# A change to a kernel

A Trainium2 kernel in raw Bass. Each change is traced through the code before it is run; then its result is given, and at the end why.

## The inputs

From the reference program:

~~~python
D_MODEL = 1024
BATCH = 1
SEQ = 256
DEPTH = 2
HEAD_DIM = 64
LRU_WIDTH = D_MODEL // 2
LRU_BLOCKS = LRU_WIDTH // HEAD_DIM
SB_HEADS = D_MODEL // 256
FOX_HEADS = D_MODEL // 256
SB_WIDTH = SB_HEADS * HEAD_DIM
FOX_WIDTH = FOX_HEADS * HEAD_DIM
D_MIX = LRU_WIDTH + SB_WIDTH + FOX_WIDTH
CONV_WIDTH = 4
LRU_C = 8.0
D_FF = 2816
Q_BLOCK = 128
N_SUB = 3
EPS = 1e-6
SPLIT_SIZES = (LRU_WIDTH, LRU_WIDTH,
               SB_WIDTH, SB_WIDTH, SB_WIDTH,
               FOX_WIDTH, FOX_WIDTH, FOX_WIDTH,
               FOX_HEADS)
N_IN = sum(SPLIT_SIZES)
SPLIT_POINTS = tuple(int(v) for v in np.cumsum(SPLIT_SIZES)[:-1])
CHUNK = 64
NEG_INF = -1e30
N_MIXERS = 4
GROUP_W = D_MODEL // N_MIXERS
D_MIX_2 = N_MIXERS * GROUP_W
POOL_WINDOWS = (2, 4, 8, 16)
N_POOL_GROUPS = len(POOL_WINDOWS)
POOL_GROUP = GROUP_W // N_POOL_GROUPS
CA_HEADS = GROUP_W // HEAD_DIM
CA_LEFT_CHUNKS = 8
CA_MAX_REL = 256
CA_REL_SIZE = CHUNK + CA_MAX_REL
SA_HEADS = GROUP_W // HEAD_DIM
def setup_inputs(seed=0):
    out = dict(first_inputs(seed))
    for name, value in second_inputs(seed + 1).items():
        if name != "x":
            out[name + "_2"] = value
    return out
def setup_inputs(seed=0):
    import zlib
    import numpy as np
    out = dict(_drawn_inputs(seed))
    spreads = {}
    factors = {'b_rgate': 8.0,
     'b_igate': 8.0,
     'g_mix_2': 3.311,
     'pool_scale_2': 4.66,
     'ca_rel_2': 2.877,
     'mla_g_cq_2': 8.0,
     'mla_g_ckv_2': 7.61,
     'g_group_2': 4.321,
     'g_ffn_2': 4.576}
    for name, (base, spread) in spreads.items():
        noise = np.random.default_rng([zlib.crc32(name.encode()), seed]).standard_normal(out[name].shape)
        drawn = base * np.exp(spread * noise) if base else spread * noise
        out[name] = jnp.asarray(drawn.astype(out[name].dtype))
    for name, factor in factors.items():
        out[name] = (out[name] * factor).astype(out[name].dtype)
    return out
~~~

## The kernel

This version passes the check below. Parts that the changes do not touch are left out, as marked.

~~~python
from contextlib import ExitStack
import numpy as np
import concourse.bass as bass
from concourse import mybir
F32 = mybir.dt.float32
F32R = mybir.dt.float32r
ALU = mybir.AluOpType
ACT = mybir.ActivationFunctionType
AX = mybir.AxisListType
D = 1024
S = 256
KD = 8
# ... lines 13 to 28 left out
    return out, at
CONST_SPEC = [("ident", 128), ("ones", 128), ("eps", 1), ("one", 1), ("bd", 128), ("ntri", 128), ("partner", 96), ("rev", 128), ("cos", 256), ("sin", 256),
              ("cnt", 512), ("causal", 128), ("nones", 128), ("chunk", 256), ("sbpos", 128), ("sb01", 128),
# ... lines 32 to 38 stand in the diff
                 (f"bmod{_l}", 48), (f"g2mix{_l}", 8), (f"gcq{_l}", 2), (f"gckv{_l}", 1),
                 (f"ggroup{_l}", 8), (f"gffn{_l}", 8), (f"wf{_l}", 32)]
VEC, NVEC = columns(VEC_SPEC)
SUBS = [("ffn", 0, 0), ("mix1", 0, 1), ("ffn", 0, 2), ("ffn", 1, 0), ("mix1", 1, 1), ("ffn", 1, 2),
        ("mix2", 0, 0), ("ffn", 0, 1), ("mix2", 1, 0), ("ffn", 1, 1)]
NSUB = len(SUBS)
NTICK = {"ffn": 33, "mix1": 14, "mix2": 14}
FIRST_ADA = 8
# ... lines 47 to 65 left out
def build(nc, A):
    ctx = ExitStack()
    with ctx:
        def sb(name, shape, dtype=F32):
            return ctx.enter_context(nc.sbuf_tensor(name, shape, dtype))
        def sem(name):
            return ctx.enter_context(nc.semaphore(name))
        PS = ctx.enter_context(nc.psum_tensor("PS", [128, 8, 512], F32))
        ring = sb("ring", [128, NSLOT, SLOT])
        X = sb("X", [128, KD, S])
        HH = sb("HH", [128, KD, S + 2], F32R)
        HL = sb("HL", [128, KD, S + 2], F32R)
# ... lines 78 to 81 left out
        SQ = sb("SQ", [128, KD, S])
        CN = sb("CN", [128, NCONST])
        VC = sb("VC", [128, NVEC])
        MOD = sb("MOD", [128, 240])
        AB = sb("AB", [128, 96])
        SM_ = sb("SMALL", [128, 188])
        R = sb("R", [128, S])
        CB = sb("CB", [128, 2, D])
        SCR_N = 22248
        scr_at = nc.sbuf_base
        SCR = sb("SCR", [128, SCR_N])
        AH = nc.alloc_sbuf_tensor_at("AH", [128, NF, S], F32R, offset=scr_at)
        AL = nc.alloc_sbuf_tensor_at("AL", [128, NF, S], F32R, offset=scr_at + 4 * NF * S)
        s_slot = [sem(f"s_slot{i}") for i in range(NSLOT)]
        s_const, s_const_rest, s_vec, s_xload = sem("s_const"), sem("s_const_rest"), sem("s_vec"), sem("s_xload")
# ... lines 97 to 104 stand in the diff
        s_pstep, s_lamr = sem("s_pstep"), sem("s_lamr")
        s_silu, s_glu, s_ah, s_al = sem("s_silu"), sem("s_glu"), sem("s_ah"), sem("s_al")
        s_op, s_x = sem("s_op"), sem("s_x")
        s_lam, s_lame, s_wfa = sem("s_lam"), sem("s_lame"), sem("s_wfa")
        s_prep, s_wfh, s_zero1, s_zero2 = sem("s_prep"), sem("s_wfh"), sem("s_zero1"), sem("s_zero2")
        s_proj = sem("s_proj")
        s_asc, s_amx, s_aex = sem("s_asc"), sem("s_amx"), sem("s_aex")
        s_atr, s_apt, s_apv = sem("s_atr"), sem("s_apt"), sem("s_apv")
        s_gnsq, s_gnss, s_gnr = sem("s_gnsq"), sem("s_gnss"), sem("s_gnr")
        s_gny, s_gnh, s_gnl = sem("s_gny"), sem("s_gnh"), sem("s_gnl")
        s_u, s_gate, s_gelusq, s_gelup, s_sig, s_lrut, s_lrue = (sem("s_" + k) for k in (
            "u", "gate", "gelusq", "gelup", "sig", "lrut", "lrue"))
        s_om, s_mult, s_ylru = sem("s_om"), sem("s_mult"), sem("s_ylru")
        s_wf, s_fabs, s_fln, s_F = sem("s_wf"), sem("s_fabs"), sem("s_fln"), sem("s_F")
        s_fxsq, s_fxss, s_fxr, s_fox = sem("s_fxsq"), sem("s_fxss"), sem("s_fxr"), sem("s_fox")
        s_z, s_zl, s_zs, s_cum, s_ze, s_spv, s_fsel = (sem("s_" + k) for k in ("z", "zl", "zs", "cum", "ze", "spv", "fsel"))
        s_tk, s_relu, s_wsum, s_sel = sem("s_tk"), sem("s_relu"), sem("s_wsum"), sem("s_sel")
        s_savt, s_sav, s_krp, s_gcq, s_msq, s_mss, s_mr, s_rq, s_mn, s_rope, s_qkr = (sem("s_" + k) for k in (
            "savt", "sav", "krp", "gcq", "msq", "mss", "mr", "rq", "mn", "rope", "qkr"))
        s_mq, s_mk, s_mv, s_mkv, s_mlamask, s_zcak = (sem("s_" + k) for k in ("mq", "mk", "mv", "mkv", "mlamask", "zcak"))
        s_t5mm, s_t5c, s_pmix, s_poolmm = (sem("s_" + k) for k in ("t5mm", "t5c", "pmix", "poolmm"))
        s_o, s_oss, s_od, s_ot, s_oh, s_ol = (sem("s_" + k) for k in ("o", "oss", "od", "ot", "oh", "ol"))
        s_op2, s_xp = sem("s_op2"), sem("s_xp")
# ... lines 128 to 130 left out
        def vec(name, i=0, n=1):
            return VC[:, VEC[name] + i:VEC[name] + i + n]
        ident, ones, bd, ntri, partner, rev, causal, nones = (const(n) for n in (
            "ident", "ones", "bd", "ntri", "partner", "rev", "causal", "nones"))
        eps = const("eps")
        one = const("one")
        chunk_of = (const("chunk")[:, 128:256], const("chunk")[:, 0:256])
        def v3(ap, a):
            return ap.rearrange("p (a s) -> p a s", a=a)
        def pair(b):
            return v3(PS[:, b, :], 2)
        units, UNIT0 = [], []
        for n, (kind, l, j) in enumerate(SUBS):
            UNIT0.append(len(units))
            if kind == "mix1":
                units += [(A[f"win{l}"][i], HALF) for i in range(8)] + [(A[f"winv{l}"][i], HALF) for i in range(2)]
                units += [(A[f"wout{l}"][i], HALF) for i in range(4)]
            elif kind == "mix2":
                units += [(A[f"win2_{l}"][i], HALF) for i in range(4)] + [(A[f"win2kv_{l}"], HALF // 2)]
                units += [(A[f"win2_{l}"][i], HALF) for i in (4, 5, 6)] + [(A[f"win2v_{l}"], HALF), (A[f"win2_{l}"][7], HALF)]
                units += [(A[f"wout2_{l}"][i], HALF) for i in range(4)]
            else:
# ... lines 153 to 159 stand in the diff
                    loads.append(("unit", UNIT0[n] + t + 1))
                loads += [("ada", i) for i, j in ada_halves(n, t) if j == 0]
        place = {load: p for p, load in enumerate(loads)}
        def ada_source(i):
            return (f"ada{i // 36}", i % 36) if i < 72 else (f"mod{(i - 72) // 24}", (i - 72) % 24)
# ... lines 165 to 173 left out
            at = 0
        def scr(n):
            a = Scratch.at
# ... lines 177 to 183 stand in the diff
        TT = v3(scr(1024), 4)
        U = v3(scr(1024), 4)
        GT = v3(scr(1024), 4)
# ... lines 187 to 200 left out
        SBS = [v3(scr(768), 2) for _ in range(2)]
# ... lines 202 to 217 left out
        IW = v3(scr(16), 2)
# ... lines 219 to 235 left out
        TCA, TSA = [[v3(scr(1024), 4), v3(scr(512), 4)] for _ in range(2)]
        SW2 = scr(1792)
        PSR = scr(256)
# ... lines 239 to 251 stand in the diff
            n = 128 * (t + 1)
            return P2_SM[a % 2][:, 0:4 * n].rearrange("p (h k) -> p h k", h=4)
# ... lines 254 to 260 left out
        def ends_in(n, u):
            kt = depth_of(n)
# ... lines 263 to 283 left out
        def turn_banks(n):
            return 2 if SUBS[n][0] == "mix1" else 1
# ... lines 286 to 292 stand in the diff
        @block.sync
# ... lines 294 to 305 stand in the diff
                    name, j = ada_source(i)
                    e.dma_start(ring[:, p % NSLOT, :], A[name][j]).then_inc(s_slot[p % NSLOT], 16)
# ... lines 308 to 318 stand in the diff
        @block.gpsimd
        def _(e):
            def toeplitz(dst, table, landed_sem):
                for c in range(4):
                    a, kt = 64 * (c % 2), c // 2
                    q0 = 64 * c - 128 * kt
                    src = bass.AP(tensor=table.tensor, offset=table.offset, ap=[[1, 64], [320, 4], [1, 256 - 64 * c]])
                    e.dma_start(dst[kt][a:a + 64, :, q0:], src).then_inc(landed_sem, 16)
            for buf in (FQ, FK, SBK, LX[:, :, 0:3]):
                e.memset(buf, 0.0).then_inc(s_zero1, 1)
            e.wait_ge(s_zero1, 2)
            for rows in (FQ[64:68, :, :], FK[96:100, :, :]):
# ... lines 331 to 339 stand in the diff
                count = 0
                def step(ins):
                    nonlocal count
                    count += 1
                    ins.then_inc(s_pstep, 1)
                    e.wait_ge(s_pstep, count)
                def ts(out, a, c1, c2, op0, op1=None):
                    return e.tensor_scalar(out, a, c1, c2, op0) if op1 is None else e.tensor_scalar(out, a, c1, c2, op0, op1)
# ... lines 348 to 356 left out
                step(e.tensor_tensor(p_, p_, z, ALU.add))
                for l in range(2):
                    ts(spl[:, 8 * l:8 * l + 4], p_[:, 4 * l:4 * l + 4], 8.0, None, ALU.mult)
                    ts(spl[:, 8 * l + 4:8 * l + 8], p_[:, 4 * l:4 * l + 4], -8.0, None, ALU.mult)
                    last = ts(SM_[:, 156 + l:157 + l], vec(f"gqk{l}"), 0.125, None, ALU.mult)
                last.then_inc(s_prep, 1)
# ... lines 363 to 369 stand in the diff
                    e.wait_ge(s_xn, 8 * n + 1)
                if kind == "mix1":
                    e.dma_start(SW1[:, :], A[f"gates{l}"]).then_inc(s_gates, 16)
                if kind == "mix2":
                    e.dma_start(SW2[:, 0:1536], A[f"mla{l}"]).then_inc(s_mlaw, 16)
                    e.dma_start(SW2[:, 1536:1792], A[f"poolw{l}"]).then_inc(s_poolw, 16)
                    row = A[f"pscale{l}"]
                    e.dma_start(PSR, bass.AP(tensor=row.tensor, offset=row.offset, ap=[[0, 128], [1, 256]])).then_inc(s_poolw, 16)
# ... lines 378 to 382 left out
                if n == 5:
# ... lines 384 to 388 left out
                    for i, buf in enumerate((QH, KH)):
                        e.dma_start(buf[96:99, :, :].rearrange("p a s -> p (a s)"), A["mlamask"][i]).then_inc(s_mlamask, 16)
                    e.wait_ge(s_t5c, 1)
# ... lines 392 to 408 stand in the diff
                for k in range(KD):
                    if first:
                        e.wait_ge(s_hh, 8 * n + k + 1)
                    mm(out, wh[:, k, :], HH[:, k, 0:S], start=k == 0, stop=False)
                    if not first:
                        mm(out, wh[:, k, :], HL[:, k, 0:S], start=False, stop=False)
                e.wait_ge(s_lo, i + 1)
                for k in range(KD):
                    last = mm(out, wl[:, k, :], HH[:, k, 0:S], start=False, stop=k == KD - 1 and not first)
                if first:
                    for k in range(KD):
                        e.wait_ge(s_hl, 8 * n + k + 1)
# ... lines 421 to 431 stand in the diff
                wh, wl = (v3(w, KD) for w in half_of(i))
                out = PS[:, b, 0:S + 2]
                if p == 0:
                    e.wait_ge(s_x, 8 * n - 3)
                e.wait_ge(s_hi, i + 1)
                if p == 3:
                    e.wait_ge(s_lo, i + 1)
                    for k in range(KD):
                        mm(out, wh[:, k, :], HH[:, k, :], start=k == 0, stop=False)
                        mm(out, wh[:, k, :], HL[:, k, :], start=False, stop=False)
                        mm(out, wl[:, k, :], HH[:, k, :], start=False, stop=k == KD - 1).then_inc(s_free if k < KD - 1 else s_half, 1)
# ... lines 443 to 460 left out
            def columns(n, u, b, freed, between=None):
                if freed:
                    e.wait_ge(s_proj, PROJ0[n] + freed)
# ... lines 464 to 467 left out
            def tokens(n, u, b, freed, between):
                e.wait_ge(s_proj, PROJ0[n] + freed)
# ... lines 470 to 493 left out
            def out_round(n, r, between):
                ks, hr = ROUNDS[SUBS[n][0]][r], down_half(n) + r * len(ROUNDS[SUBS[n][0]][0])
                m8 = 8 * MIX_AT[n]
                for c in range(KD):
# ... lines 498 to 502 left out
                    if r == 1 and c >= 4:
                        e.wait_ge(s_x, 8 * n + c - 3)
                    for j, k in enumerate(ks):
# ... lines 506 to 520 left out
                            last.then_inc(s_half, 1)
                        elif j == len(ks) - 1:
# ... lines 523 to 528 stand in the diff
                banks = (4, 5, 0, 1, 2, 3)
                for i in range(KD * kt):
                    c, k, g = i // kt, i % kt, i % 8
# ... lines 532 to 535 left out
                    if k == 0 and c >= len(banks):
                        e.wait_ge(s_x, 8 * n + c - len(banks) + 1)
# ... lines 538 to 544 left out
                    last = mm(out, wl[:, g, :], xh(k), start=False, stop=k == kt - 1)
                    if g == 7:
# ... lines 547 to 552 stand in the diff
                    if f >= 5:
                        e.wait_ge(s_glu, NF * j + f - 4)
# ... lines 555 to 561 left out
            def mixer1(n):
                l = SUBS[n][1]
                a0, r0, p0, o0 = ATT0[n], TR0[n], PROJ0[n], OUT0[n]
                def gate(i):
                    if i == 0:
                        e.wait_ge(s_gates, 16 * (l + 1))
                        e.wait_ge(s_proj, p0 + 2)
# ... lines 569 to 625 left out
                def stick_sums(p):
                    e.wait_ge(s_zs, 2 * l + p + 1)
                    for h in (2 * p, 2 * p + 1):
                        c, s_ = PS[:, 2 + h, 0:384], SBS[p][:, h % 2, :]
# ... lines 630 to 689 left out
            def mixer2(n):
# ... lines 691 to 831 left out
                e.wait_ge(s_proj, p0 + 4)
# ... lines 833 to 870 left out
                e.wait_ge(s_proj, p0 + 10)
# ... lines 872 to 880 left out
                    4: (lambda: attend(a0 + 5, 1, r0 + 9, o0 + 7, of_ca),),
                    6: (lambda: turned_out(n, o0 + 7),),
# ... lines 883 to 901 stand in the diff
                if kind == "mix1":
                    mixer1(n)
                elif kind == "mix2":
                    mixer2(n)
                else:
                    ffn(n)
# ... lines 908 to 921 stand in the diff
            def step(ins):
                count["step"] += 1
                ins.then_inc(s_astep, 1)
                e.wait_ge(s_astep, count["step"])
            def lnexp():
                e.preload_act_table_set(LNEXP)
            def hi_half(i):
                u = i // 2
                if u >= len(units):
                    return
                w = units[u][1]
                e.wait_ge(*landed(("unit", u)))
                if i >= NSPLIT:
                    e.wait_ge(s_half, i - NSPLIT + 1)
                e.activation(half_of(i)[0], slot_of(("unit", u))[:, w * (i % 2):w * (i % 2) + w], ACT.Copy).then_inc(s_hi, 1)
            def hi(u):
                hi_half(2 * u)
                hi_half(2 * u + 1)
            def gained(m, c):
                e.wait_ge(s_x, 8 * m - 7 + c)
                if c == 0:
                    e.wait_ge(s_ab, m + 1)
                    shift = MOD[:, 24 * m:24 * m + 8].rearrange("p (k o) -> p k o", o=1).to_broadcast([128, KD, 2])
                    e.activation(HH[:, :, S:S + 2], shift, ACT.Copy)
                e.activation(HH[:, c, 0:S], X[:, c, :], ACT.Copy, scale=AB[:, 8 * m + c:8 * m + c + 1]).then_inc(s_yh, 1)
# ... lines 947 to 963 stand in the diff
            def renewed(n, c):
                if c == KD - 1:
                    hi_half(2 * (UNIT0[n + 1] + 1))
                if n + 1 < NSUB:
# ... lines 968 to 973 stand in the diff
                        hi(UNIT0[n] + u + 1)
                    for c in ends_in(n, u - (NTICK[SUBS[n][0]] - depth_of(n) // 2)):
                        renewed(n, c)
            def ffn(n):
                j = FFN_AT[n]
                def rounded(f):
                    e.wait_ge(s_glu, NF * j + f + 1)
                    e.activation(AH[:, f, :], G6[:, 3 + f % 3, :], ACT.Copy).then_inc(s_ah, 1)
                if n > 0:
# ... lines 983 to 986 left out
                    for f in range(2):
                        e.wait_ge(s_early, 2 * (n - 1) + f + 1)
                        e.activation(G6[:, 4 * f, :], G6[:, 4 * f, :], ACT.Silu, bias=SM_[:, 160 + 2 * f:161 + 2 * f],
                                     scale=1.0).then_inc(s_silu, 1)
                for f in range(2 if n > 0 else 0, NF):
                    if n > 0 and f == 2:
                        rounded(0)
                    else:
                        hi(UNIT0[n] + f + 1)
                    if f > 0:
# ... lines 997 to 1002 stand in the diff
                    e.activation(G6[:, f % 3, :], PS[:, up_bank(f), 0:256], ACT.Silu).then_inc(s_silu, 1)
                hi_half(2 * (UNIT0[n] + NF + 1) + 1)
# ... lines 1005 to 1011 left out
            def shifted(n, u, out):
# ... lines 1013 to 1015 left out
                last.then_inc(s_proj, 1)
            def tile_scale(n, o):
# ... lines 1018 to 1021 left out
                e.activation(rs, ss, ACT.Exp, scale=-0.5).then_inc(s_oss, 1)
            def tile_out(n, o):
                at, t = OTILES[SUBS[n][0]][o - OUT0[n]]
                e.wait_ge(s_ot, o + 1)
                for c in range(2):
                    last = e.activation(YH[:, at + c, 128 * t:128 * t + 128], PS[:, turn_bank(n, o), 256 + 128 * c:384 + 128 * c], ACT.Copy,
                                        scale=vec(gains_of(n), at + c))
                last.then_inc(s_oh, 1)
            def mixer1(n):
# ... lines 1031 to 1033 left out
                def projected(u, out, b, scale=1.0):
                    e.wait_ge(s_half, h0 + 2 * u + 2)
                    e.activation(out, pair(b), ACT.Copy, scale=scale).then_inc(s_proj, 1)
                def gate_out(i):
                    e.wait_ge(s_gate, 4 * l + i + 1)
                    for g in range(2):
                        bias = VEC[f"br{l}"] + 4 * g + i
                        last = e.activation(G[:, i, g, :], PS[:, 2 + i, 256 * g:256 * g + 256], ACT.Sigmoid,
                                            bias=VC[:, bias:bias + 1], scale=1.0)
                    last.then_inc(s_sig, 1)
                def stick_logs(p):
# ... lines 1045 to 1048 left out
                    e.activation(l_, l_, ACT.Ln, bias=one, scale=1.0).then_inc(s_zl, 1)
                def stick_weights(p):
                    e.wait_ge(s_cum, 2 * l + p + 1)
                    e.activation(SBL[p], PS[:, 2 + 2 * p:4 + 2 * p, 0:384], ACT.Exp).then_inc(s_ze, 1)
                def exponents(t):
                    p3, s3, st = softmax_of(t), score_bank(n, (2, 4)[t], t), stat[t]
                    e.wait_ge(s_amx, a0 + t + 1)
                    for h in range(4):
                        last = e.activation(p3[:, h, :], s3[:, h, :], ACT.Exp, bias=st[:, h:h + 1], scale=1.0,
                                            accum_out=st[:, 8 + h:9 + h])
# ... lines 1059 to 1149 left out
            def mixer2(n):
# ... lines 1151 to 1169 left out
                def exponents2(a, t, scale, turns):
# ... lines 1171 to 1174 left out
                    for h in range(4):
                        last = e.activation(p3[:, h, :], s3[:, h, :], ACT.Exp, bias=st[:, at + h:at + h + 1], scale=scale,
                                            accum_out=st[:, 8 + h:9 + h])
# ... lines 1178 to 1228 left out
                e.activation(MV, pair(7), ACT.Copy).then_inc(s_mkv, 1)
# ... lines 1230 to 1255 left out
                e.activation(CAK[64:128, 1:4:2, :], src[64:128, :, :], ACT.Copy).then_inc(s_proj, 1)
# ... lines 1257 to 1272 left out
                hi(u0 + 13)
                tile_out(n, o0 + 7)
# ... lines 1275 to 1297 stand in the diff
                if kind == "mix1":
                    mixer1(n)
                elif kind == "mix2":
# ... lines 1301 to 1311 stand in the diff
            def step(ins):
                count["step"] += 1
                ins.then_inc(s_dstep, 1)
                e.wait_ge(s_dstep, count["step"])
            def ts(out, a, s1, s2, op0, op1):
                return e.tensor_scalar(out, a, s1, s2, op0) if s2 is None else e.tensor_scalar(out, a, s1, s2, op0, op1)
            def tt(out, a, b, op):
                return e.tensor_tensor(out, a, b, op)
            def stt(out, a, s, b, op0, op1):
                return e.scalar_tensor_tensor(out=out, in0=a, scalar=s, in1=b, op0=op0, op1=op1)
            def lo_half(i):
# ... lines 1323 to 1328 left out
                tt(wl, slot_of(("unit", u))[:, w * (i % 2):w * (i % 2) + w], wh.bitcast(F32), ALU.subtract).then_inc(s_lo, 1)
            def lo(u):
                lo_half(2 * u)
# ... lines 1332 to 1337 stand in the diff
                ins = e.tensor_tensor_reduce(out=w, in0=w, in1=CB[:, 0 if i < 72 else 1, :], scale=1.0, scalar=bias, op0=ALU.mult, op1=ALU.add,
# ... lines 1339 to 1355 stand in the diff
                    e.wait_ge(s_hh, 8 * m + k + 1)
                    stt(HL[:, k, 0:S], SQ[:, k, :], MOD[:, 24 * m + k:24 * m + k + 1], HH[:, k, 0:S].bitcast(F32), ALU.add,
                        ALU.subtract).then_inc(s_hl, 1)
            def gained(m, c):
                e.wait_ge(s_yh, 8 * m - 7 + c)
                if c == 0:
                    shift = MOD[:, 24 * m:24 * m + 8].rearrange("p (k o) -> p k o", o=1).to_broadcast([128, KD, 2])
                    tt(HL[:, :, S:S + 2], shift, HH[:, :, S:S + 2].bitcast(F32), ALU.subtract)
# ... lines 1364 to 1370 stand in the diff
                tt(out, b[:, :, 0:S], R.rearrange("p (o s) -> p o s", o=1).to_broadcast([128, 2, S]), ALU.mult).then_inc(s_early, 1)
            def gates(n):
                gcol = MOD[:, 24 * n + 16:24 * n + 24]
                e.wait_ge(s_mod, 12 * n + 12)
# ... lines 1375 to 1380 left out
            def residual(n, c):
                e.wait_ge(*summed(n, c))
                banks = (4, 5, 0, 1, 2, 3)
                stt(X[:, c, :], PS[:, banks[c % 6], 0:256], MOD[:, 24 * n + 16 + c:24 * n + 17 + c], X[:, c, :], ALU.mult,
                    ALU.add).then_inc(s_x, 1)
            def down(n):
# ... lines 1387 to 1389 left out
                for t in range(first, NTICK[kind]):
                    if t > NF:
# ... lines 1392 to 1397 stand in the diff
            def ffn(n):
                j = FFN_AT[n]
                def product(f):
                    e.wait_ge(s_silu, NF * j + f + 1)
                    if n > 0 and f < 2:
                        ins = stt(G6[:, 3 + f, :], G6[:, 4 * f + 1, :], SM_[:, 161 + 2 * f:162 + 2 * f], G6[:, 4 * f, :], ALU.add, ALU.mult)
                    else:
                        ins = tt(G6[:, 3 + f % 3, :], PS[:, up_bank(f), 256:512], G6[:, f % 3, :], ALU.mult)
                    ins.then_inc(s_glu, 1)
                def remainder(f):
                    e.wait_ge(s_ah, NF * j + f + 1)
                    tt(AL[:, f, :], G6[:, 3 + f % 3, :], AH[:, f, :].bitcast(F32), ALU.subtract).then_inc(s_al, 1)
# ... lines 1410 to 1432 left out
            def diagonal(n, o):
# ... lines 1434 to 1436 left out
                ts(DG[o % 2], ident, SM_[:, 114 + o % 2:115 + o % 2], None, ALU.mult, None).then_inc(s_od, 1)
# ... lines 1438 to 1449 left out
            def mixer1(n):
# ... lines 1451 to 1484 left out
                def stick_softplus(p):
                    s_ = SBS[p]
# ... lines 1487 to 1588 left out
            def mixer2(n):
# ... lines 1590 to 1593 left out
                def index_sum(t):
# ... lines 1595 to 1598 left out
                    for h in range(8):
                        e.wait_ge(s_relu, 6 * l + (h // 4 + 1 if t == 0 else 3 + h // 2))
                        ins = stt(sc, rl[:, h, :], IW[:, t, h:h + 1], chunk_of[t] if h == 0 else sc, ALU.mult, ALU.add)
# ... lines 1602 to 1640 left out
                def maxima2(a, t, scaled=False):
                    st = stat[a % 2]
                    e.wait_ge(s_asc, a + 1)
                    ins = e.tensor_reduce(st[:, 0:4], score_bank(n, 2, t), AX.X, ALU.max, negate=True)
                    if scaled:
                        step(ins)
                        e.wait_ge(s_rq, l + 1)
                        ins = ts(st[:, 4:8], st[:, 0:4], rq[:, t:t + 1], None, ALU.mult, None)
# ... lines 1649 to 1762 left out
                for c in range(KD):
                    e.wait_ge(*summed2(n, 1, c))
                    stt(X[:, c, :], out_bank2(n, 1, c), MOD[:, 24 * n + 16 + c:24 * n + 17 + c], X[:, c, :], ALU.mult,
                        ALU.add).then_inc(s_x, 1)
# ... lines 1767 to 1794 stand in the diff
                    e.wait_ge(s_const_rest, 16)
                if kind == "mix1":
                    mixer1(n)
                elif kind == "mix2":
                    mixer2(n)
                else:
                    ffn(n)
                if n == 4:
# ... lines 1803 to 1809 stand in the diff
        a = np.asarray(a, np.float32)
        c[0:a.shape[0], CONST[name]:CONST[name] + a.shape[1]] = a
    i = np.arange(128)
    put("ident", np.eye(128))
# ... lines 1814 to 1847 left out
def lay_out(a):
# ... lines 1849 to 1854 left out
    def blocks(w):
        k, m = w.shape
        b = w.reshape(k // 128, 128, m // 128, 128).transpose(2, 0, 1, 3).reshape(-1, 16, 128, 128)
        return np.ascontiguousarray(b.transpose(0, 2, 1, 3)).reshape(-1, 128, 2048)
    out = {"x": a["x"][0], "consts": constants()}
    v = np.zeros((128, NVEC), np.float32)
# ... lines 1861 to 1868 stand in the diff
        col(f"bada{l}", a["b_ada"][l])
        col(f"gnorm{l}", a["g_norm"][l])
        col(f"convw{l}", a["conv_w"][l])
        col(f"convb{l}", a["conv_b"][l])
        col(f"br{l}", a["b_rgate"][l])
# ... lines 1874 to 1931 left out
        out[f"wout2_{l}"] = np.concatenate([blocks(w[list(ks)].reshape(-1, 1024)) for ks in ROUNDS["mix2"]])
        w = np.stack([a["ffn_w1_2"][l], a["ffn_w3_2"][l]], axis=1).reshape(1024, 2, NF, 128)
        out[f"ffn13_{l}"] = panels(w.transpose(0, 2, 1, 3).reshape(1024, 2 * NF * 128), 256)
        out[f"ffn2_{l}"] = blocks(a["ffn_w2_2"][l])
    mask = np.zeros((2, 3, 4, 256), np.float32)
# ... lines 1937 to 1942 stand in the diff
    return out
def program(nc, arrays):
    A = {}
    for name, x in arrays.items():
        A[name] = nc.dram_tensor("in_" + name, x.shape, F32, kind="ExternalInput").ap()
    A["t5rel"] = nc.dram_tensor("t5rel", (4, 320), F32, kind="Internal").ap()
    A["out"] = nc.dram_tensor("out", (256, 1024), F32, kind="ExternalOutput").ap()
# ... lines 1950 to 1958 left out
~~~

## The check

Each version is built for the chip and then run in the instruction-level simulator with its race detector on. The run must end, and the outputs must be finite and agree with the reference within bounds. A version can fail by a data race, a semaphore race, a deadlock, NaN or inf, wrong values, a read of memory that it has not written, or a refusal by the build. The simulator fills memory that was never written with NaN and refuses most reads of bytes that still belong to an earlier tile.

## Change 1, to the kernel above

~~~diff
--- before.py
+++ after.py
@@ -32,7 +32,7 @@
               ("onehot", 320)]
 CONST, NCONST = columns(CONST_SPEC)
 FIRST = CONST["bd"]
-VEC_SPEC = [("c", 8), ("c2", 8), ("gfinal", 8), ("t5", 4), ("lam", 8)]
+VEC_SPEC = [("gfinal", 8), ("t5", 4), ("lam", 8)]
 for _l in range(2):
     VEC_SPEC += [(f"bada{_l}", 72), (f"gnorm{_l}", 24), (f"convw{_l}", 16), (f"convb{_l}", 4), (f"br{_l}", 4),
                  (f"bi{_l}", 4), (f"gmix{_l}", 8), (f"gqk{_l}", 2), (f"bf{_l}", 1),
@@ -97,8 +97,9 @@
         s_gates, s_mlaw, s_poolw = sem("s_gates"), sem("s_mlaw"), sem("s_poolw")
         s_t5, s_toe_sa, s_toe_ca, s_out = sem("s_t5"), sem("s_toe_sa"), sem("s_toe_ca"), sem("s_out")
         s_hi, s_lo, s_half = sem("s_hi"), sem("s_lo"), sem("s_half")
-        s_c, s_cmm, s_cb, s_mod = sem("s_c"), sem("s_cmm"), sem("s_cb"), sem("s_mod")
+        s_cload, s_cb, s_mod, s_shift = sem("s_cload"), sem("s_cb"), sem("s_mod"), sem("s_shift")
         s_astep, s_dstep = sem("s_astep"), sem("s_dstep")
+        s_xr, s_xg, s_fss, s_frs, s_fa, s_fd = (sem("s_" + k) for k in ("xr", "xg", "fss", "frs", "fa", "fd"))
         s_xt, s_x0, s_sq, s_ss, s_r = sem("s_xt"), sem("s_x0"), sem("s_sq"), sem("s_ss"), sem("s_r")
         s_xn, s_hh, s_hl = sem("s_xn"), sem("s_hh"), sem("s_hl")
         s_ab, s_yh, s_yl, s_psum, s_free, s_early = (sem("s_" + k) for k in ("ab", "yh", "yl", "psum", "free", "early"))
@@ -153,7 +154,7 @@
                 up, down = (f"up{l}{j // 2}", f"down{l}{j // 2}") if n < 6 else (f"ffn13_{l}", f"ffn2_{l}")
                 units += [(A[up][i], HALF) for i in range(NF)] + [(A[down][i], HALF) for i in range(11)]
         UNIT0.append(len(units))
-        loads = [("ada", i) for i in range(FIRST_ADA)] + [("unit", 0)]
+        loads = [("ada", (i + 4) % 8) for i in range(FIRST_ADA)] + [("unit", 0)]
         for n in range(NSUB):
             for t in range(NTICK[SUBS[n][0]]):
                 if UNIT0[n] + t + 1 < len(units):
@@ -177,7 +178,7 @@
             Scratch.at += n
             assert Scratch.at <= SCR_N, Scratch.at
             return SCR[:, a:a + n]
-        x_rows = SCR[:, 0:2048].rearrange("p (t d) -> p t d", t=2)
+        x_rows, xr_rows = (SCR[:, a:a + 2048].rearrange("p (t d) -> p t d", t=2) for a in (0, 2048))
         G6 = SCR[:, 2 * NF * S:2 * NF * S + 1536].rearrange("p (i s) -> p i s", i=6)
         G = scr(2048).rearrange("p (i g s) -> p i g s", i=4, g=2)
         AA = v3(scr(1024), 4)
@@ -239,13 +240,13 @@
         assert Scratch.at <= SCR_N - 512
         CAK = SQ[:, 0:4, :]
         OT = [SQ[:, 4 + i, :] for i in range(4)]
-        OUT = SCR[:, 0:2048].rearrange("p (t d) -> p t d", t=2)
+        XG = v3(SCR[:, 13000:15048], KD)
+        OUT = SCR[:, 15200:17248].rearrange("p (t d) -> p t d", t=2)
         stat = [SM_[:, 32 + 16 * i:48 + 16 * i] for i in range(4)]
         spl = SM_[:, 96:112]
-        ca = SM_[:, 0:16]
-        def ca_of(j):
-            return SM_[:, j:j + 1]
-        cb = SM_[:, 16:32]
+        rs0, rs1 = SM_[:, 0:2], SM_[:, 2:4]
+        def first_rank(i):
+            return (i + 4) % 8 if i < FIRST_ADA else i
         def softmax_of(t):
             return v3(P_SM[t], 4)
         def softmax2_of(a, t):
@@ -286,7 +287,7 @@
         def turn_bank(n, o):
             return 6 + o % 2 if SUBS[n][0] == "mix1" else 7
         def up_bank(f):
-            return 2 + 2 * f if f < 2 else (7, 0, 1, 2, 3)[(f - 2) % 5]
+            return 2 + f if f < 2 else (7, 0, 1, 2, 3)[(f - 2) % 5]
         def gains_of(n):
             return f"gmix{SUBS[n][1]}" if SUBS[n][0] == "mix1" else f"ggroup{SUBS[n][1]}"
         block = ctx.enter_context(nc.Block())
@@ -294,12 +295,16 @@
         def _(e):
             e.dma_start(VC[:, :], A["vecs"]).then_inc(s_vec, 16)
             e.dma_start(CN[:, 0:FIRST], A["consts"][:, 0:FIRST]).then_inc(s_const, 16)
-            e.dma_start(x_rows, A["x"].rearrange("(t p) d -> p t d", p=128)).then_inc(s_xload, 16)
+            crow = A["crow"]
+            def spread_c(v):
+                row = bass.AP(tensor=crow.tensor, offset=crow.offset + D * v, ap=[[0, 128], [1, D]])
+                e.dma_start(CB[:, v, :], row).then_inc(s_cload, 16)
+            spread_c(0)
             for p, (kind, i) in enumerate(loads):
                 if p >= NSLOT:
                     was, j = loads[p - NSLOT]
                     if was == "ada":
-                        e.wait_ge(s_mod, j + 1)
+                        e.wait_ge(s_mod, first_rank(j) + 1)
                     else:
                         e.wait_ge(s_lo, 2 * j + 2)
                 if kind == "ada":
@@ -308,11 +313,15 @@
                 else:
                     source, n = units[i]
                     e.dma_start(ring[:, p % NSLOT, 0:2 * n], source).then_inc(s_slot[p % NSLOT], 16)
+                if p == 1:
+                    e.dma_start(x_rows, A["x"].rearrange("(t p) d -> p t d", p=128)).then_inc(s_xload, 16)
+                if p == 13:
+                    spread_c(1)
                 if p == 14:
                     e.dma_start(CN[:, FIRST:], A["consts"][:, FIRST:]).then_inc(s_const_rest, 16)
-            for t in range(2):
-                for g in range(2):
-                    e.wait_ge(s_proj, 40 + 2 * t + g + 1)
+            for g in range(2):
+                for t, done in enumerate((s_fa, s_fd)):
+                    e.wait_ge(done, g + 1)
                     e.dma_start(A["out"][128 * t:128 * t + 128, 512 * g:512 * g + 512],
                                 OUT[:, t, 512 * g:512 * g + 512]).then_inc(s_out, 16)
             e.wait_ge(s_out, 64)
@@ -331,9 +340,9 @@
                 e.dma_start(rows.rearrange("p a s -> p (a s)"), A["onehead"]).then_inc(s_fsel, 16)
             def square_sums(m):
                 for c in range(1, KD - 1):
-                    e.wait_ge(s_sq, 8 * m + c + 1)
+                    e.wait_ge(s_sq, 8 * m - 7 + c)
                     if c > 1:
-                        e.wait_ge(s_psum, 6 * m + c - 1)
+                        e.wait_ge(s_psum, 6 * m + c - 7)
                     e.tensor_tensor(SQ[:, c, :], SQ[:, c - 1, :], SQ[:, c, :], ALU.add).then_inc(s_psum, 1)
             def softplus():
                 z, x, s_, q_, p_ = SM_[:, 128:136], SM_[:, 136:144], SM_[:, 164:172], SM_[:, 172:180], SM_[:, 180:188]
@@ -363,7 +372,6 @@
                 for l in range(2):
                     e.wait_ge(s_wfa, l + 1)
                     e.tensor_tensor(WFL[:, l, :], vec(f"wf{l}", 0, 32), WFH[:, l, :].bitcast(F32), ALU.subtract).then_inc(s_wfh, 1)
-            square_sums(0)
             softplus()
             for n, (kind, l, _) in enumerate(SUBS):
                 if n > 0:
@@ -392,17 +400,12 @@
                     e.dma_start(A["t5rel"], SW2[0:4, 0:320]).then_inc(s_t5, 16)
                     e.wait_ge(s_t5, 16)
                     toeplitz(TSA, A["t5rel"], s_toe_sa)
-                square_sums(n + 1)
+                if n + 1 < NSUB:
+                    square_sums(n + 1)
         @block.tensor
         def _(e):
             def mm(out, lhsT, rhs, start=True, stop=True, skip=False):
                 return e.matmul(out, lhsT, rhs, start=start, stop=stop, skip_group_check=skip)
-            def spread_c(v):
-                for g in range(2):
-                    for k in range(4):
-                        j = KD * v + 4 * g + k
-                        last = mm(PS[:, 2 + 2 * v + g, 128 * k:128 * k + 128], ca_of(j).to_broadcast([128, 128]), ident)
-                    last.then_inc(s_cmm, 1)
             def cols(i, n, out, first):
                 wh, wl = (v3(w, KD) for w in half_of(i))
                 e.wait_ge(s_hi, i + 1)
@@ -421,11 +424,11 @@
                         last = mm(out, wh[:, k, :], HL[:, k, 0:S], start=False, stop=k == KD - 1)
                 last.then_inc(s_half, 1)
             def sum_squares(m):
-                e.wait_ge(s_psum, 6 * m + 6)
-                if m > 0:
-                    e.wait_ge(s_r, m)
+                e.wait_ge(s_psum, 6 * m)
+                if m > 1:
+                    e.wait_ge(s_r, m - 1)
                 mm(PS[:, 6, 0:256], ones, SQ[:, KD - 2, :], start=True, stop=False)
-                e.wait_ge(s_sq, 8 * m + 8)
+                e.wait_ge(s_sq, 8 * m)
                 mm(PS[:, 6, 0:256], ones, SQ[:, KD - 1, :], start=False, stop=True).then_inc(s_ss, 1)
             def early(n, p, b):
                 i = 2 * UNIT0[n] + p
@@ -523,6 +526,18 @@
                             last.then_inc(s_op2, 1)
                     for step in between.get(c, ()):
                         step()
+            def turned_back(c):
+                e.wait_ge(s_xg, c + 1)
+                for t in range(2):
+                    last = e.transpose(PS[:, (6 if c < 4 else 0) + t, 128 * (c % 4):128 * (c % 4) + 128], XG[:, c, 128 * t:128 * t + 128], ident)
+                if c % 4 == 3:
+                    last.then_inc(s_xt, 1)
+            def token_sums(c):
+                e.wait_ge(s_sq, 8 * NSUB - 8 + c + 1)
+                for t in range(2):
+                    last = mm(PS[:, 2, t:t + 1], SQ[:, c, 128 * t:128 * t + 128], one, start=c == 0 and t == 0, stop=c == KD - 1, skip=True)
+                if c == KD - 1:
+                    last.then_inc(s_fss, 1)
             def out_proj(n, xh, xl, ready):
                 kt = depth_of(n)
                 h0 = down_half(n)
@@ -547,6 +562,18 @@
                         last.then_inc(s_half, 1)
                     elif k == kt - 1:
                         last.then_inc(s_op, 1)
+                    if n == NSUB - 1 and k == kt - 1:
+                        if c >= 2:
+                            turned_back(c - 2)
+                        if c == 6:
+                            for b in range(5):
+                                token_sums(b)
+                if n == NSUB - 1:
+                    turned_back(6)
+                    token_sums(5)
+                    token_sums(6)
+                    token_sums(7)
+                    turned_back(7)
             def ffn(n):
                 j = FFN_AT[n]
                 for f in range(NF):
@@ -883,19 +910,16 @@
                 })
                 out_round(n, 1, {})
             e.wait_ge(s_const, 16)
-            e.wait_ge(s_c, 1)
-            spread_c(0)
-            spread_c(1)
             e.wait_ge(s_xload, 16)
-            for c in range(KD):
-                if c in (2, 4):
-                    e.wait_ge(s_cb, c // 2)
-                for t in range(2):
-                    last = e.transpose(PS[:, c % 6, 128 * t:128 * t + 128], x_rows[:, t, 128 * c:128 * c + 128], ident)
-                last.then_inc(s_xt, 1)
-                if c + 1 >= 6 and c + 1 < KD:
-                    e.wait_ge(s_x0, c - 4)
-            sum_squares(0)
+            for rows, b in ((x_rows, 0), (xr_rows, 4)):
+                if b == 4:
+                    e.wait_ge(s_xr, 2)
+                for c in range(KD):
+                    for t in range(2):
+                        q = 256 * (c % 2) + 128 * t
+                        last = e.transpose(PS[:, b + c // 2, q:q + 128], rows[:, t, 128 * c:128 * c + 128], ident)
+                    if c % 2:
+                        last.then_inc(s_xt, 1)
             for n, (kind, l, _) in enumerate(SUBS):
                 if n == 1:
                     e.wait_ge(s_const_rest, 16)
@@ -908,14 +932,6 @@
                 if n == 4:
                     e.wait_ge(s_xp, 8 * MIX_AT[n] + 8)
                     bias_of_distance()
-            sum_squares(NSUB)
-            for t in range(2):
-                for g in range(2):
-                    for j in range(4):
-                        c = 4 * g + j
-                        e.wait_ge(s_xn, 80 + c + 1)
-                        last = e.transpose(PS[:, 2 * t + g, 128 * j:128 * j + 128], SQ[:, c, 128 * t:128 * t + 128], ident)
-                    last.then_inc(s_xt, 1)
         @block.scalar
         def _(e):
             count = {"step": 0, "half": 0}
@@ -947,17 +963,16 @@
             def square(m, c):
                 e.activation(SQ[:, c, :], X[:, c, :], ACT.Square).then_inc(s_sq, 1)
             def norm(m):
-                e.wait_ge(s_ss, m + 1)
+                e.wait_ge(s_ss, m)
                 step(e.activation(R[:, :], PS[:, 6, 0:256], ACT.Ln, bias=eps, scale=1.0 / D))
                 e.activation(R[:, :], R[:, :], ACT.Exp, scale=-0.5).then_inc(s_r, 1)
-                if 0 < m < NSUB:
-                    hi_half(2 * UNIT0[m] + 3)
+                hi_half(2 * UNIT0[m] + 3)
             def normalised(m):
                 for c in range(KD):
                     e.wait_ge(s_xn, 8 * m + c + 1)
-                    if m > 0 and c < KD - 1:
+                    if c < KD - 1:
                         e.wait_ge(s_free, 7 * (m - 1) + c + 1)
-                    elif m > 0:
+                    else:
                         e.wait_ge(s_half, 2 * UNIT0[m] + 4)
                     e.activation(HH[:, c, 0:S], SQ[:, c, :], ACT.Identity, bias=MOD[:, 24 * m + c:24 * m + c + 1],
                                  scale=1.0).then_inc(s_hh, 1)
@@ -968,6 +983,8 @@
                     gained(n + 1, c)
                 e.wait_ge(s_x, 8 * n + c + 1)
                 square(n + 1, c)
+                if n + 1 == NSUB and c < KD - 1:
+                    e.activation(XG[:, c, :], X[:, c, :], ACT.Copy, scale=vec("gfinal", c)).then_inc(s_xg, 1)
             def down(n):
                 for u in range(NTICK[SUBS[n][0]])[-depth_of(n) // 2:]:
                     if u > NF:
@@ -997,6 +1014,9 @@
                         rounded(f - 1)
                     if f == NF - 1:
                         hi_half(2 * (UNIT0[n] + NF + 1))
+                    if n == 0 and f == 16:
+                        e.wait_ge(s_cload, 32)
+                        e.activation(CB[:, 1, :], CB[:, 1, :], ACT.Silu).then_inc(s_cb, 1)
                     if f >= 3:
                         e.wait_ge(s_al, NF * j + f - 2)
                     e.wait_ge(s_half, 2 * (UNIT0[n] + f) + 2)
@@ -1275,23 +1295,37 @@
                 hi(u0 + 14)
                 for c in range(KD):
                     renewed(n, c)
+            e.wait_ge(s_cload, 16)
+            e.activation(CB[:, 0, :], CB[:, 0, :], ACT.Silu).then_inc(s_cb, 1)
             lnexp()
-            e.wait_ge(s_vec, 16)
-            step(e.activation(cb, VC[:, VEC["c"]:VEC["c"] + 16], ACT.Exp, scale=-1.0))
-            e.wait_ge(s_const, 16)
-            for c in range(KD):
-                e.wait_ge(s_xt, c + 1)
-                e.activation(X[:, c, :], PS[:, c % 6, 0:256], ACT.Copy).then_inc(s_x0, 1)
-            for c in range(KD):
-                e.wait_ge(s_x0, c + 1)
-                square(0, c)
             e.wait_ge(s_lam, 1)
             e.activation(SM_[:, 136:144], SM_[:, 128:136], ACT.Exp, scale=-1.0).then_inc(s_lame, 1)
+            e.wait_ge(s_const, 16)
+            e.wait_ge(s_xload, 16)
+            for t in range(2):
+                step(e.activation(xr_rows[:, t, :], x_rows[:, t, :], ACT.Square, accum_out=rs0[:, t:t + 1]))
+            step(e.activation(rs0, rs0, ACT.Ln, bias=eps, scale=1.0 / D))
+            step(e.activation(rs0, rs0, ACT.Exp, scale=-0.5))
+            for t in range(2):
+                e.activation(xr_rows[:, t, :], x_rows[:, t, :], ACT.Copy, scale=rs0[:, t:t + 1]).then_inc(s_xr, 1)
+            for b in range(4):
+                e.wait_ge(s_xt, b + 1)
+                e.activation(X[:, 2 * b:2 * b + 2, :], pair(b), ACT.Copy).then_inc(s_x0, 1)
             for i in range(2):
                 e.activation(WFH[:, i, :], vec(f"wf{i}", 0, 32), ACT.Copy).then_inc(s_wfa, 1)
-            norm(0)
-            normalised(0)
-            hi(0)
+            e.wait_ge(s_ab, 1)
+            for c in range(KD):
+                e.wait_ge(s_xt, 4 + c // 2 + 1)
+                if c % 2 == 0:
+                    e.wait_ge(s_shift, c // 2 + 1)
+                else:
+                    e.wait_ge(s_mod, 4 + c // 2 + 1)
+                xr, gain, shift = PS[:, 4 + c // 2, 256 * (c % 2):256 * (c % 2) + 256], AB[:, c:c + 1], MOD[:, c:c + 1]
+                e.activation(SQ[:, c, :], xr, ACT.Identity, bias=shift, scale=gain).then_inc(s_xn, 1)
+                e.activation(HH[:, c, 0:S], xr, ACT.Identity, bias=shift, scale=gain).then_inc(s_hh, 1)
+                if c == 5:
+                    hi_half(0)
+            hi_half(1)
             for n, (kind, l, _) in enumerate(SUBS):
                 if n == 1:
                     e.wait_ge(s_const_rest, 16)
@@ -1301,11 +1335,15 @@
                     mixer2(n)
                 else:
                     ffn(n)
-                norm(n + 1)
-            for t in range(2):
-                for g in range(2):
-                    e.wait_ge(s_xt, 8 + 2 * t + g + 1)
-                    e.activation(OUT[:, t, 512 * g:512 * g + 512], PS[:, 2 * t + g, :], ACT.Copy).then_inc(s_proj, 1)
+                if n + 1 < NSUB:
+                    norm(n + 1)
+            e.wait_ge(s_fss, 1)
+            step(e.activation(rs1, PS[:, 2, 0:2], ACT.Ln, bias=eps, scale=1.0 / D))
+            step(e.activation(rs1, rs1, ACT.Exp, scale=-0.5))
+            e.activation(rs0, rs1, ACT.Copy).then_inc(s_frs, 1)
+            for g in range(2):
+                e.wait_ge(s_xt, 8 + g + 1)
+                e.activation(OUT[:, 0, 512 * g:512 * g + 512], PS[:, (6, 0)[g], :], ACT.Copy, scale=rs1[:, 0:1]).then_inc(s_fa, 1)
         @block.vector
         def _(e):
             count = {"step": 0}
@@ -1332,6 +1370,8 @@
                 lo_half(2 * u + 1)
             def ada_half(i, j):
                 if j == 0:
+                    if i == 72:
+                        e.wait_ge(s_cb, 2)
                     e.wait_ge(*landed(("ada", i)))
                 bias = vec(f"bada{i // 36}", 2 * (i % 36) + j) if i < 72 else vec(f"bmod{(i - 72) // 24}", 2 * ((i - 72) % 24) + j)
                 w = slot_of(("ada", i))[:, D * j:D * j + D]
@@ -1339,17 +1379,19 @@
                                              accum_out=MOD[:, 2 * i + j:2 * i + j + 1])
                 if j == 1:
                     ins.then_inc(s_mod, 1)
+                elif i < 4:
+                    ins.then_inc(s_shift, 1)
             def ada(n, t):
                 for i, j in ada_halves(n, t):
                     ada_half(i, j)
             def gains(m):
                 g = vec(f"gnorm{m // 3}", 8 * (m % 3), 8) if m < 6 else vec((f"g2mix{(m - 6) // 2}", f"gffn{(m - 6) // 2}")[m % 2], 0, 8)
-                e.wait_ge(s_mod, 12 * m + 8)
+                e.wait_ge(s_mod, 12 * m + 8 if m > 0 else 4)
                 stt(AB[:, 8 * m:8 * m + 8], MOD[:, 24 * m + 8:24 * m + 16], 1.0, g, ALU.add, ALU.mult).then_inc(s_ab, 1)
             def norm(m):
-                e.wait_ge(s_r, m + 1)
+                e.wait_ge(s_r, m)
                 for c in range(KD):
-                    gain = AB[:, 8 * m + c:8 * m + c + 1] if m < NSUB else vec("gfinal", c)
+                    gain = AB[:, 8 * m + c:8 * m + c + 1]
                     stt(SQ[:, c, :], X[:, c, :], gain, R[:, :], ALU.mult, ALU.mult).then_inc(s_xn, 1)
             def normalised(m):
                 for k in range(KD):
@@ -1364,7 +1406,7 @@
                 stt(HL[:, c, 0:S], X[:, c, :], AB[:, 8 * m + c:8 * m + c + 1], HH[:, c, 0:S].bitcast(F32), ALU.mult,
                     ALU.subtract).then_inc(s_yl, 1)
             def early(n, u, out):
-                e.wait_ge(s_r, n + 1)
+                e.wait_ge(s_r, n)
                 e.wait_ge(s_half, 2 * (UNIT0[n] + u) + 2)
                 b = PS[:, 2 + 2 * u:4 + 2 * u, :]
                 e.tensor_copy(SM_[:, 160 + 2 * u:162 + 2 * u].rearrange("p (a o) -> p a o", o=1), b[:, :, S:S + 1])
@@ -1392,6 +1434,9 @@
                         lo(UNIT0[n] + t + 1)
                     for c in ends_in(n, t - first):
                         residual(n, c)
+                        if n == NSUB - 1 and c == KD - 1:
+                            e.wait_ge(s_x, 8 * NSUB)
+                            ts(XG[:, c, :], X[:, c, :], vec("gfinal", c), None, ALU.mult, None).then_inc(s_xg, 1)
                         if n + 1 < NSUB:
                             gained(n + 1, c)
                     ada(n, t)
@@ -1767,28 +1812,27 @@
                     if c > 0:
                         gained(n + 1, c - 1)
                 gained(n + 1, KD - 1)
-            e.wait_ge(s_astep, 1)
-            step(ts(cb, cb, 1.0, None, ALU.add, None))
-            step(e.reciprocal(cb, cb))
-            tt(ca, cb, VC[:, VEC["c"]:VEC["c"] + 16], ALU.mult).then_inc(s_c, 1)
-            for v in range(2):
-                e.wait_ge(s_cmm, 2 * v + 2)
-                e.tensor_copy(CB[:, v, :], PS[:, 2 + 2 * v:4 + 2 * v, :].rearrange("p a s -> p (a s)")).then_inc(s_cb, 1)
-            e.wait_ge(s_cb, 2)
+            e.wait_ge(s_vec, 16)
             stt(SM_[:, 128:136], vec("lam", 0, 8), -1.0, vec("lam", 0, 8), ALU.mult, ALU.max).then_inc(s_lam, 1)
-            ada_half(0, 0)
+            e.wait_ge(s_cb, 1)
+            ada_half(4, 0)
+            ada_half(4, 1)
             e.wait_ge(s_lame, 1)
             step(ts(SM_[:, 164:172], SM_[:, 136:144], 2.0, None, ALU.add, None))
             ts(SM_[:, 128:136], vec("lam", 0, 8), -1.0, 0.0, ALU.mult, ALU.max)
             e.reciprocal(SM_[:, 164:172], SM_[:, 164:172]).then_inc(s_lamr, 1)
-            ada_half(0, 1)
-            for i in range(1, FIRST_ADA):
+            for i in range(5, 8):
                 ada_half(i, 0)
                 ada_half(i, 1)
             gains(0)
-            e.wait_ge(s_ab, 1)
-            norm(0)
-            normalised(0)
+            def first_remainder(k):
+                e.wait_ge(s_hh, k + 1)
+                tt(HL[:, k, 0:S], SQ[:, k, :], HH[:, k, 0:S].bitcast(F32), ALU.subtract).then_inc(s_hl, 1)
+            for k in range(KD):
+                ada_half(k // 2, k % 2)
+                if k > 0:
+                    first_remainder(k - 1)
+            first_remainder(KD - 1)
             lo(0)
             for n, (kind, l, _) in enumerate(SUBS):
                 if n == 1:
@@ -1803,7 +1847,10 @@
                     e.wait_ge(s_t5mm, 1)
                     e.wait_ge(s_x, 8 * n + 8)
                     e.tensor_copy(SW2[0:4, 0:320], PS[0:4, 7, 0:320]).then_inc(s_t5c, 1)
-            norm(NSUB)
+            e.wait_ge(s_frs, 1)
+            for g in range(2):
+                e.wait_ge(s_xt, 8 + g + 1)
+                ts(OUT[:, 1, 512 * g:512 * g + 512], PS[:, (7, 1)[g], :], rs1[:, 1:2], None, ALU.mult, None).then_inc(s_fd, 1)
 def constants():
     c = np.zeros((128, NCONST), np.float32)
     def put(name, a):
@@ -1861,8 +1908,6 @@
     def col(name, x, i=0):
         x = np.asarray(x).reshape(-1, 128).T
         v[:, VEC[name] + i:VEC[name] + i + x.shape[1]] = x
-    col("c", a["c"][0])
-    col("c2", a["c_2"][0])
     col("gfinal", a["g_final_2"])
     v[0:32, VEC["t5"]:VEC["t5"] + 4] = a["t5_table_2"]
     for l in range(2):
@@ -1937,6 +1982,7 @@
     for j in range(3):
         mask[0, j, :, 0:64 * (j + 1)] = 1.0
         mask[1, j, :, 64 * (j + 1):64 * (j + 2)] = -BIG
+    out["crow"] = np.concatenate([a["c"][0].reshape(1, -1), a["c_2"][0].reshape(1, -1)])
     out["onehead"] = np.repeat(np.eye(4, dtype=np.float32), 256, axis=1)
     out["mlamask"] = mask.reshape(2, 3, 1024)
     out["vecs"] = v
~~~

### Trace

1. The diff, hunk by hunk.
- `VEC_SPEC` loses `c`, `c2`; the two `col` calls go; an input `crow` appears.
- Semaphores: `s_c`, `s_cmm` go; `s_cload`, `s_shift`, `s_xr`, `s_xg`, `s_fss`, `s_frs`, `s_fa`, `s_fd` come.
- `loads` begins with ada 4,5,6,7,0,1,2,3, and `first_rank` inverts that.
- `xr_rows` is SCR 2048:4096, `XG` is SCR 13000:15048, `OUT` is SCR 15200:17248; `rs0`, `rs1` are SM_ 0:4.
- `up_bank` gives 2, 3 for f<2 instead of 2, 4.
- Sync spreads `crow` into `CB`, loads x at p==1, and stores on `s_fa`/`s_fd`.
- Gpsimd and tensor drop the norm of m=0 and m=10 and renumber `s_sq`, `s_psum`, `s_r`, `s_ss`.
- Tensor transposes x into banks 0-3 and scaled x into 4-7; in the last ffn it adds `turned_back` (banks 6,7,0,1) and `token_sums` (bank 2).
- Scalar does the first norm and writes `XG` for c<7; vector writes `XG` for c==7, starts with ada 4-7, and writes half of `OUT`.

2. Ring order. `first_rank(4)` is 0 and `first_rank(0)` is 4, matching both `loads` and the vector order 4,5,6,7 then `ada_half(k // 2, k % 2)`. `gains(0)` reads MOD 8:16, which is ada 4-7, at `s_mod` 4. For c=0 scalar waits `s_shift` 1 (ada 0, j=0 writes MOD column 0); for c=1 `s_mod` 5; for c=7 `s_mod` 8. All agree.

3. Does the interleave deadlock? At k=5 vector needs `s_hh` 5 only after `ada_half(2,1)`, and scalar's c=5 needs `s_mod` 7, which that half supplies. At k=7 vector writes `ada_half(3,1)` before it waits for `s_hh` 7. `hi_half(0)` at c==5 needs unit 0, load p=8, whose slot reuse waits on an earlier load's `s_mod`, which vector can reach with `s_hh` at 6. No cycle.

4. `s_cload` is shared by two DMAs; the Trainium skill's DMA page warns that a count of 16 can be filled by the engines of a second DMA in flight. Can that happen here? `spread_c(1)` follows p==13. A slot is at least 2048 floats (8 KiB), since ada halves use `D * j:D * j + D`; thirteen such slots plus SCR's 88,992 bytes and X, HH, HL, SQ, CB exceed the 208 KiB per partition, so NSLOT is below 13. Sync therefore has waited for `s_mod` of at least 1, and `ada_half(4, 0)` follows `s_cb` 1, which follows the wait for 16. The first DMA has landed before the second is issued. Closed.

5. `CB[:, 1, :]` gets Silu at n==0, f==16; vector waits `s_cb` 2 at i==72. Unit 17 lies far past p=13 in `loads`, so the second spread has been issued by then. Ada 72 is the 73rd load of that kind and cannot be reached in the first sixteen ticks with ring slots held. The printed lines show no cycle.

6. First transposes. `s_xt` reaches 4 for x and 8 for scaled x; scalar waits `b + 1` and `4 + c // 2 + 1`. `pair(b)` holds features 2b and 2b+1 at 0:256 and 256:512, matching `q`. `xr_rows` is written by Square, then by Copy after stepped instructions, and tensor waits `s_xr` 2. Scalar no longer waits `s_vec` before reading `wf`, but `s_lam` 1 comes from vector after its own `s_vec` wait.

7. `up_bank` in n=0: f=0 writes bank 2, f=1 bank 3, f=2 bank 7. All eight `s_hh` are waited for in the first panel, and those activations follow the copies out of banks 0-3. f=5 reuses bank 2 at `s_glu` 1 and f=6 reuses bank 3 at `s_glu` 2, after products 0 and 1. Any hidden use of `up_bank` by the early panels is left out.

8. Counts with m=0 gone: `s_sq` for m is 8(m-1)+c+1, and `8 * m - 7 + c` equals it; `6 * m + c - 7` equals 6(m-1)+c-1. `s_xn` gains eight from scalar, then vector's `norm(1)` waits `s_r` 1, so the two incrementers are ordered there.

9. The tail's banks. At c==6 `turned_back(4)` writes banks 0 and 1 after `s_xg` 5, hence after residuals 2 and 3 read them. `token_sums(0)` writes bank 2 right after that same wait, hence after residual 4. Its start flag clears bank 2's bits once; column 1 overwrites first and later sums add, as the PSUM page of the Trainium skill describes. The bank accesses close.

10. `s_xg` has two incrementing engines. Scalar increments in `renewed` for c=0..6: `if n + 1 == NSUB and c < KD - 1: ... then_inc(s_xg, 1)`. Vector increments for c==7 after `e.wait_ge(s_x, 8 * NSUB)`. Tensor waits `e.wait_ge(s_xg, c + 1)`. Can vector's increment arrive before scalar's seventh?

11. Trace of the last ffn, kt=22, eight blocks per half, sixteen per unit. c=5 ends at i=131 (down unit 8), c=6 at i=153 (unit 9), c=7 at i=175 (unit 10). Scalar at u=30 runs `renewed` for c=5; at u=31 it first runs `hi` for unit 10, then `renewed` for c=6. Tensor's c=7 needs `s_hi` of unit 10, so scalar's `XG[:, 5, :]` precedes the end of c=7. Waits up to `s_xg` 6 are safe.

12. For c=6 no such link exists. Vector's residual 7 waits for the summed c=7. Tensor reaches that through `hi`/`lo` of unit 10, `s_x`, and at c==6 `s_xg` 5 and `s_sq` 77, none of which follows scalar's `XG[:, 6, :]`. The added wait on `s_x` 80 concerns vector's own increments only. So vector may raise `s_xg` from 6 to 7 while scalar still squares or copies c=6.

13. `turned_back(6)` waits for 7. Six from scalar plus one from vector meet it as well as seven from scalar, and then `XG[:, 6, :]` would be read unwritten. The usual timing favours scalar, since c=7 takes 22 more blocks, but timing is not an order. `turned_back(7)`, waiting for 8, is unambiguous.

14. The end: `rs1` is stepped before `s_frs`; `OUT` halves use banks 6, 0 on scalar and 7, 1 on vector, after `s_xt` 9 and 10; stores wait `s_fa` and `s_fd`, one writer each. These close.

15. Weighing: the setup, ring and bank reuse hold on the printed lines. The one fault is `s_xg`, where scalar's increment for c=6 and vector's for c=7 are unordered and either can meet the wait for 7. The forecast is a semaphore race, with the read of `XG[:, 6, :]` as the data that it exposes.

Verdict before the run: it fails with a semaphore race (chance of passing: 24 in 100).

### Result

The version failed with a semaphore race.

~~~text
SemaphoreRace: DVE (I-22706) increments semaphore 125:s_xg from 7 to 8 and is not ordered after PE (I-15742)'s wait for it >= 7, which can be met by Activation (I-19251) (incremented it to 7) and also by this update: on hardware the wait may pass after either.
~~~

## Trying a fix

Steps 12 and 13 found this fault: DVE's increment of `s_xg` to 8 is vector's for c=7, Activation's to 7 is `renewed` for c=6, and PE's wait for 7 is `turned_back(6)`. Vector's increment must follow scalar's seven, which a wait on `s_xg` there supplies.

~~~diff
--- before.py
+++ after.py
@@ -1437,4 +1437,5 @@
                         if n == NSUB - 1 and c == KD - 1:
                             e.wait_ge(s_x, 8 * NSUB)
+                            e.wait_ge(s_xg, KD - 1)
                             ts(XG[:, c, :], X[:, c, :], vec("gfinal", c), None, ALU.mult, None).then_inc(s_xg, 1)
                         if n + 1 < NSUB:
~~~

Vector's increment now follows all seven that PE's wait for 7 counts, so only scalar can meet that wait. Scalar's copy for c=6 needs `s_x` 79, which residual 6 has already raised, so the new wait closes no cycle on the printed lines. No count or space total changes. The remaining risk is a second fault in the reworked start or tail that this race hid. Chance of passing: 85 in 100.

The patched version passed the check.

The run confirms that one wait removes the reported race and that no second fault hid behind it in the simulator; the patched version was not run on a chip. It cures the fault. It gives up the overlap of vector's last copy with scalar's c = 6 copy. "must follow scalar's seven" is too strong: an increment ordered after tensor's wait for 7 would be safe too, and a semaphore of its own for vector's column would also remove the fault.

## Why change 1 failed

The rule, from the message and the tools' source, is that where each increment adds 1, as here, an increment which a wait does not count must be ordered after that wait or after the increments that it counts. Before the change, vector's `norm(NSUB)` alone raised `s_xn` for these eight columns, so each count named one column.

A run on the chip could go wrong: the Trainium skill's overview says engines synchronise only through semaphores, so an early vector increment lets tensor transpose `XG[:, 6, :]` before scalar's write.

The trace in hindsight. The verdict before the run was right, by the real cause. Steps 12 and 13 decided it, and both hold. Step 11 rests partly on the left-out body of `ends_in`, and step 5 on that of `ada_halves`; step 7 left the early panels open. The pass of the patched version, which differs only by a wait on `s_xg`, settles for the simulator the doubts about the ring order, `s_cload`, `up_bank` and the tail's banks; it settles nothing about the chip.

To carry over. When a change splits one counted series between two engines on one semaphore, check for each waited value that every increment it does not count is ordered after that wait or after the increments that it counts; if one is ordered after neither, the count does not say which element is ready.
